# A change to a kernel

A Trainium2 kernel in Tile. Each change is traced through the code before it is run; then its result is given, and at the end why.

## The reference

~~~python
import math
import jax, jax.numpy as jnp
from jax import lax
import numpy as np
D_MODEL = 1024
BATCH = 1
SEQ = 1024
DEPTH = 2
BLOCK_Q = 128
EPS = 1e-6
MLA_HEADS = 6
MLA_Q_LORA = 384
MLA_KV_LORA = 256
MLA_NOPE = 64
MLA_ROPE = 32
MLA_V = 64
ROPE_THETA = 10000.0
DSA_HEADS = 5
DSA_DIM = 64
IDX_HEADS = 8
IDX_DIM = 64
DSA_TOPK = 256
SB_HEADS = 5
SB_DIM = 64
REL_BUCKETS = 32
REL_MAX_DIST = 128
D_FF = -(-8 * D_MODEL // (3 * 256)) * 256
PLE_DIM = 256
MIX_WIDTH = MLA_HEADS * MLA_V + DSA_HEADS * DSA_DIM + SB_HEADS * SB_DIM
IN_SPLITS = (MLA_Q_LORA, MLA_KV_LORA, MLA_ROPE,
             DSA_HEADS * DSA_DIM, DSA_DIM, DSA_DIM,
             IDX_HEADS * IDX_DIM, IDX_DIM, IDX_HEADS,
             SB_HEADS * SB_DIM, SB_HEADS * SB_DIM, SB_HEADS * SB_DIM)
D_IN = sum(IN_SPLITS)
kernel_name = "hybrid_mla_dsa_stickbreak_trunk"
def rms_norm(x, g):
    xf = x.astype(jnp.float32)
    y = xf * lax.rsqrt(jnp.mean(xf * xf, axis=-1, keepdims=True) + EPS)
    return (y * g.astype(jnp.float32)).astype(x.dtype)
def apply_rope(x, pos):
    half = x.shape[-1] // 2
    inv = ROPE_THETA ** (-jnp.arange(half, dtype=jnp.float32) / half)
    ang = pos.astype(jnp.float32)[:, None] * inv[None, :]
    cos = jnp.cos(ang)[None, :, None, :].astype(x.dtype)
    sin = jnp.sin(ang)[None, :, None, :].astype(x.dtype)
    x1, x2 = x[..., :half], x[..., half:]
    return jnp.concatenate([x1 * cos - x2 * sin, x1 * sin + x2 * cos], axis=-1)
def t5_bucket(dist):
    max_exact = REL_BUCKETS // 2
    d = jnp.maximum(dist, 1).astype(jnp.float32)
    large = max_exact + (jnp.log(d / max_exact) / math.log(REL_MAX_DIST / max_exact)
                         * (REL_BUCKETS - max_exact)).astype(jnp.int32)
    large = jnp.minimum(large, REL_BUCKETS - 1)
    return jnp.where(dist < max_exact, dist, large)
def mixer_block(q0, pos, mla_q, mla_k, mla_v, dsa_q, dsa_k, dsa_v,
                idx_q, idx_k, idx_w, sb_q, sb_k, sb_v, rel_bias, topk):
    B = mla_q.shape[0]
    sl = lambda a: lax.dynamic_slice_in_dim(a, q0, BLOCK_Q, axis=1)
    qpos = q0 + jnp.arange(BLOCK_Q, dtype=jnp.int32)
    causal = pos[None, :] <= qpos[:, None]
    strict = pos[None, :] < qpos[:, None]
    s = jnp.einsum('bqhd,bkhd->bhqk', sl(mla_q), mla_k).astype(jnp.float32) * (MLA_NOPE + MLA_ROPE) ** -0.5
    s = jnp.where(causal[None, None], s, -jnp.inf)
    pr = jax.nn.softmax(s, axis=-1).astype(mla_v.dtype)
    o_mla = jnp.einsum('bhqk,bkhd->bqhd', pr, mla_v).reshape(B, BLOCK_Q, MLA_HEADS * MLA_V)
    ilog = jnp.einsum('bqhd,bkd->bqhk', sl(idx_q), idx_k) * IDX_DIM ** -0.5
    isc = jnp.einsum('bqhk,bqh->bqk', jax.nn.relu(ilog), sl(idx_w)).astype(jnp.float32)
    isc = jnp.where(causal[None], isc, -jnp.inf)
    _, sel = lax.top_k(isc, topk)
    valid = sel <= qpos[None, :, None]
    gather = jax.vmap(lambda a, i: a[i])
    kg = gather(dsa_k, sel)
    vg = gather(dsa_v, sel)
    bias = rel_bias[t5_bucket(jnp.maximum(qpos[None, :, None] - sel, 0))]
    a = (jnp.einsum('bqhd,bqjd->bhqj', sl(dsa_q), kg).astype(jnp.float32) * DSA_DIM ** -0.5
         + jnp.transpose(bias, (0, 3, 1, 2)).astype(jnp.float32))
    a = jnp.where(valid[:, None], a, -jnp.inf)
    pa = jax.nn.softmax(a, axis=-1).astype(vg.dtype)
    o_dsa = jnp.einsum('bhqj,bqjd->bqhd', pa, vg).reshape(B, BLOCK_Q, DSA_HEADS * DSA_DIM)
    z = jnp.einsum('bqhd,bkhd->bhqk', sl(sb_q), sb_k).astype(jnp.float32) * SB_DIM ** -0.5
    m = strict[None, None]
    l1m = jnp.where(m, jax.nn.log_sigmoid(-z), 0.0)
    suffix = lax.cumsum(l1m, axis=3, reverse=True) - l1m
    w = jnp.where(m, jnp.exp(jax.nn.log_sigmoid(z) + suffix), 0.0).astype(sb_v.dtype)
    o_sb = jnp.einsum('bhqk,bkhd->bqhd', w, sb_v).reshape(B, BLOCK_Q, SB_HEADS * SB_DIM)
    return jnp.concatenate([o_mla, o_dsa, o_sb], axis=-1)
def setup_inputs(seed: int = 0) -> dict:
    key = jax.random.key(seed)
    ks = jax.random.split(key, 18)
    f32 = jnp.float32
    nrm = lambda k, shape, scale: jax.random.normal(k, shape, f32) * scale
    gain = lambda k, shape: 1.0 + 0.05 * jax.random.normal(k, shape, f32)
    return {
        "x": nrm(ks[0], (BATCH, SEQ, D_MODEL), 1.0),
        "p": nrm(ks[1], (DEPTH, BATCH, SEQ, PLE_DIM), 1.0),
        "w_in": nrm(ks[2], (DEPTH, D_MODEL, D_IN), D_MODEL ** -0.5),
        "attn_norm": gain(ks[3], (DEPTH, D_MODEL)),
        "mla_q_norm": gain(ks[4], (DEPTH, MLA_Q_LORA)),
        "mla_w_uq": nrm(ks[5], (DEPTH, MLA_Q_LORA, MLA_HEADS * (MLA_NOPE + MLA_ROPE)), MLA_Q_LORA ** -0.5),
        "mla_kv_norm": gain(ks[6], (DEPTH, MLA_KV_LORA)),
        "mla_w_ukv": nrm(ks[7], (DEPTH, MLA_KV_LORA, MLA_HEADS * (MLA_NOPE + MLA_V)), MLA_KV_LORA ** -0.5),
        "rel_bias": nrm(ks[8], (REL_BUCKETS, DSA_HEADS), 0.5),
        "w_o": nrm(ks[9], (DEPTH, MIX_WIDTH, D_MODEL), MIX_WIDTH ** -0.5),
        "ffn_norm": gain(ks[10], (DEPTH, D_MODEL)),
        "w_gate": nrm(ks[11], (DEPTH, D_MODEL, D_FF), D_MODEL ** -0.5),
        "w_up": nrm(ks[12], (DEPTH, D_MODEL, D_FF), D_MODEL ** -0.5),
        "w_down": nrm(ks[13], (DEPTH, D_FF, D_MODEL), D_FF ** -0.5),
        "ple_norm": gain(ks[14], (DEPTH, D_MODEL)),
        "w_ple_gate": nrm(ks[15], (DEPTH, D_MODEL, D_MODEL), D_MODEL ** -0.5),
        "w_ple_proj": nrm(ks[16], (DEPTH, PLE_DIM, D_MODEL), PLE_DIM ** -0.5),
        "final_norm": gain(ks[17], (D_MODEL,)),
    }
def reference(x, p, w_in, attn_norm, mla_q_norm, mla_w_uq, mla_kv_norm, mla_w_ukv,
              rel_bias, w_o, ffn_norm, w_gate, w_up, w_down, ple_norm, w_ple_gate,
              w_ple_proj, final_norm):
    B, S, _ = x.shape
    n_blk = S // BLOCK_Q
    topk = min(DSA_TOPK, S // 4)
    pos = jnp.arange(S, dtype=jnp.int32)
    offsets = [int(o) for o in np.cumsum(IN_SPLITS)[:-1]]
    starts = jnp.arange(n_blk, dtype=jnp.int32) * BLOCK_Q
    h = x
    for i in range(DEPTH):
        hn = rms_norm(h, attn_norm[i])
        proj = hn @ w_in[i]
        (c_q, c_kv, k_rope, dq, dk, dv, iq, ik, iw, sq, sk, sv) = jnp.split(proj, offsets, axis=-1)
        q = (rms_norm(c_q, mla_q_norm[i]) @ mla_w_uq[i]).reshape(B, S, MLA_HEADS, MLA_NOPE + MLA_ROPE)
        q = jnp.concatenate([q[..., :MLA_NOPE], apply_rope(q[..., MLA_NOPE:], pos)], axis=-1)
        kv = (rms_norm(c_kv, mla_kv_norm[i]) @ mla_w_ukv[i]).reshape(B, S, MLA_HEADS, MLA_NOPE + MLA_V)
        kr = apply_rope(k_rope[:, :, None, :], pos)
        mla_k = jnp.concatenate([kv[..., :MLA_NOPE],
                                 jnp.broadcast_to(kr, (B, S, MLA_HEADS, MLA_ROPE))], axis=-1)
        mla_v = kv[..., MLA_NOPE:]
        dsa_q = dq.reshape(B, S, DSA_HEADS, DSA_DIM)
        idx_q = iq.reshape(B, S, IDX_HEADS, IDX_DIM)
        idx_w = iw * IDX_HEADS ** -0.5
        sb_q = sq.reshape(B, S, SB_HEADS, SB_DIM)
        sb_k = sk.reshape(B, S, SB_HEADS, SB_DIM)
        sb_v = sv.reshape(B, S, SB_HEADS, SB_DIM)
        blocks = lax.map(lambda q0: mixer_block(q0, pos, q, mla_k, mla_v, dsa_q, dk, dv,
                                                idx_q, ik, idx_w, sb_q, sb_k, sb_v,
                                                rel_bias, topk), starts)
        mix = jnp.transpose(blocks, (1, 0, 2, 3)).reshape(B, S, MIX_WIDTH)
        h = h + mix @ w_o[i]
        hf = rms_norm(h, ffn_norm[i])
        h = h + (jax.nn.silu(hf @ w_gate[i]) * (hf @ w_up[i])) @ w_down[i]
        g = jax.nn.sigmoid(rms_norm(h, ple_norm[i]) @ w_ple_gate[i])
        h = h + g * (p[i] @ w_ple_proj[i])
    return rms_norm(h, final_norm)
_drawn_inputs = setup_inputs
def setup_inputs(seed=0):
    import zlib
    import numpy as np
    out = dict(_drawn_inputs(seed))
    spreads = {}
    factors = {'mla_q_norm': 8.0, 'mla_kv_norm': 6.962, 'ple_norm': 5.027}
    for name, (base, spread) in spreads.items():
        noise = np.random.default_rng([zlib.crc32(name.encode()), seed]).standard_normal(out[name].shape)
        drawn = base * np.exp(spread * noise) if base else spread * noise
        out[name] = __import__('jax').numpy.asarray(drawn.astype(out[name].dtype))
    for name, factor in factors.items():
        out[name] = (out[name] * factor).astype(out[name].dtype)
    return out
~~~

## The kernel

This version passes the check below. Parts that the changes do not touch are left out, as marked.

~~~python
import math
from contextlib import ExitStack, contextmanager
import concourse.bass as bass
import concourse.tile as tile
from concourse import mybir
from concourse._compat import with_exitstack
F32 = mybir.dt.float32
R = mybir.dt.float32r
BF = mybir.dt.bfloat16
I32 = mybir.dt.int32
AF = mybir.ActivationFunctionType
ALU = mybir.AluOpType
AX = mybir.AxisListType
T = 1024
D = 1024
DT = D // 128
NT = T // 128
DEPTH = 2
HALF = 512
# ... lines 20 to 30 left out
D_IN = 2664
FIRST = ((O_DQ + 256, O_DQ + 320), (O_IK, O_IK + 64))
MIX_ORDER = (6, 7, 0, 1, 2, 3, 4, 5)
TC_ARGS = {"schedule_with_timeline_sim": True}
MANUAL = {mybir.EngineType.PE}
TOPK_RATE = (1.1, 1.2)
BUBBLE = 6
NORM_LATER = 1
PTS, AS, VS = 2, 2, 2
WR, WH, WL, ACTS, TMPS, MIXS = 3, 2, 2, 26, 3, 2
FASTEST = 0.3
CUT = 3
PIECE = 256
VAL_AT = 6
STEP_W, STEPS = (4.0, 1.0), (220, 380)
SPARSE_W = 1.0
NORM_AT = (8, 5)
BIAS_AT = 60
DELAY, PAUSE = 24, 6
AHEAD, EVAC = -3000, -1000
LAG = (3, 3)
DENSE = {"in": 1188, "full": 2622, "last": 2028}
ATT = (256, 500, 356, 400)
TOPK_W = (51, 157)
def f32(ap):
    return ap.bitcast(F32)
def weave(main, side, main_total, side_total, finished, clock):
    credit, left, side_left = 0.0, float(main_total), float(side_total)
    for w in main:
        credit += w * min(side_left / max(left, 1.0), FASTEST)
        while credit > 0:
            v = next(side, -1)
            if v is None:
                credit = 0.0
            elif v < 0:
                side_left = credit = 0.0
            else:
                credit -= v
                side_left = max(side_left - v, 0.0)
        left -= w
    idle = 0
    while not finished():
        idle = idle + 1 if next(side, 0) is None else 0
        clock[0] += 10000 * (idle == 1)
        assert idle < 3
@with_exitstack
def trunk(ctx: ExitStack, tc, x, p, w_in, attn_norm, mla_q_norm, mla_w_uq, mla_kv_norm, mla_w_ukv,
          rel_bias, w_o, ffn_norm, w_gate, w_up, w_down, ple_norm, w_ple_gate, w_ple_proj, final_norm,
          rope, buckets, swap, out):
    nc = tc.nc
    PE, ACT, DVE, POOL = nc.tensor, nc.scalar, nc.vector, nc.gpsimd
    def pool(name, bufs=1, **kw):
        return ctx.enter_context(tc.tile_pool(name=name, bufs=bufs, **kw))
    const = pool("const")
    wp = pool("wp", 2)
    dp = pool("dp", 2)
# ... lines 87 to 93 stand in the diff
    def S_tile():
        return psS.tile([128, 2, HALF], F32, name="S")
    def T_tile():
        return psT.tile([128, HALF], F32, name="T")
    def D_tile():
        return psD.tile([128, HALF], F32, name="D")
    def act_tile(dt=R):
        return dp.tile([128, HALF], dt, name="act", bufs=ACTS)
    def h_tile():
        return dp.tile([128, HALF], F32, name="h", bufs=8)
    def spare_tile(m):
        if m < 6:
            return ap.tile([128, T], F32, name="P" if m < 4 else "A", bufs=4 if m < 4 else 2)[:, :HALF]
        if m == 6:
            return ap.tile([128, T], F32, name="kraw")[:, :HALF]
        return ap.tile([128, NT, 64], F32, name="vraw").rearrange("p t c -> p (t c)")
    def tmp_tile(dt=F32):
        return dp.tile([128, HALF], dt, name="tmp", bufs=TMPS)
    def stage_tile(dt=F32):
        return dp.tile([128, HALF], dt, name="stg", bufs=3)
    def rr_tile():
        return dp.tile([128, HALF], F32, name="rr", bufs=3)
    identF = const.tile([128, 128], F32, name="identF")
    POOL.memset(identF, 0.0)
    POOL.affine_select(identF, identF, pattern=[[-1, 128]], compare_op=ALU.not_equal, fill=1.0,
                       base=0, channel_multiplier=1)
    identB = const.tile([128, 128], BF, name="identB")
    DVE.tensor_copy(identB, identF)
    flipF = tmp_tile()[:, :128]
    POOL.memset(flipF, 0.0)
    POOL.affine_select(flipF, flipF, pattern=[[1, 128]], compare_op=ALU.not_equal, fill=1.0,
                       base=-127, channel_multiplier=1)
    flipR = const.tile([128, 128], R, name="flipR")
    DVE.tensor_copy(flipR, flipF)
    maskF = tmp_tile()[:, :128]
    POOL.memset(maskF, 0.0)
    POOL.affine_select(maskF, maskF, pattern=[[-1, 128]], compare_op=ALU.is_ge, fill=NEG,
                       base=0, channel_multiplier=1)
    maskC = const.tile([128, 128], BF, name="maskC")
    DVE.tensor_copy(maskC, maskF)
    maskS = const.tile([128, 128], BF, name="maskS")
    POOL.memset(maskS, 0.0)
    POOL.affine_select(maskS, maskS, pattern=[[-1, 128]], compare_op=ALU.is_gt, fill=NEG,
                       base=0, channel_multiplier=1)
    ones = const.tile([128, 1], F32, name="ones")
    DVE.memset(ones, 1.0)
    zeros = const.tile([128, 128], F32, name="zeros")
    DVE.memset(zeros, 0.0)
    s_q = const.tile([128, 1], F32, name="s_q")
    DVE.memset(s_q, 0.125)
    s_qk = const.tile([128, 1], F32, name="s_qk")
    DVE.memset(s_qk, 1.0)
    DVE.memset(s_qk[:64], 0.125)
    swp = const.tile([104, 128], F32, name="swp")
    def split_w(raw, hi, lo, *order):
        if order:
# ... lines 150 to 175 left out
    def load_x(half):
        xt = []
        for c in range(2):
            xt.append([])
            for t in range(4):
                r = slice((half * 4 + t) * 128, (half * 4 + t + 1) * 128)
                a = act_tile(F32)
                nc.sync.dma_start(a, x[0, r, c * HALF:(c + 1) * HALF])
                xt[c].append(a)
            if half == 0 and c == 0:
# ... lines 186 to 227 left out
        (px, wx, mx, done), (py, wy, my) = x, y()
# ... lines 229 to 243 left out
    class Norm:
        def __init__(self, n, gain=None, scale=1.0):
            self.n, self.gain, self.scale = n, gain, scale
            self.acc = self.sums = self.rep = None
            self.res, self.pending, self.i = [], [], 0
        def tile(self, src):
            d, self.i = self.i, self.i + 1
            late = self.i > self.n - 2
            if self.gain is not None:
                g = self.gain[:, d:d + 1]
                hi, lo = act_tile(), act_tile()
                with priority(AHEAD if late else EVAC):
                    ACT.activation(hi, src, AF.Copy, scale=g)
                    DVE.scalar_tensor_tensor(lo, src, g, f32(hi), op0=ALU.mult, op1=ALU.subtract)
                self.res.append((hi, lo))
            if self.sums is not None:
                return
            if d == 0:
                self.acc = rr_tile()
                ACT.activation(self.acc, src, AF.Square)
            else:
                with priority(AHEAD if late else 0):
                    sq = tmp_tile()
                    ACT.activation(sq, src, AF.Square)
                    (DVE if late else POOL).tensor_tensor(self.acc, self.acc, sq, op=ALU.add)
# ... lines 269 to 275 left out
        def rstd(self):
            if self.sums is not None:
                ps = self.sums
            else:
                ps = T_tile()
                for t in range(4):
                    PE.matmul(ps[:, t:t + 1], self.acc[:, t * 128:(t + 1) * 128], ones, start=True, stop=True)
            with priority(AHEAD):
# ... lines 284 to 289 left out
                for _ in range(3):
# ... lines 291 to 293 left out
                if self.scale != 1.0:
                    DVE.tensor_scalar(y, y, self.scale, None, op0=ALU.mult)
            return y
        def replicate(self, factor=None):
            ps = T_tile()
# ... lines 299 to 319 left out
    h_d = {i: scratch(f"h{i}", DT, 128, HALF) for i in range(2)}
    sc = {}
    for L in range(DEPTH):
        for i in range(2):
            k = (L, i)
            sc["iq", k] = [scratch(f"iq{L}{i}{j}", 128, HALF) for j in range(4)]
            sc["dq", k] = [scratch(f"dq{L}{i}{j}", 128, HALF) for j in range(3)]
            sc["dk", k] = scratch(f"dk{L}{i}", 64, HALF)
            sc["kr", k] = scratch(f"kr{L}{i}", 32, HALF)
            sc["sb", k] = [scratch(f"sb{L}{i}{j}", 128, HALF) for j in range(SB_H)]
            sc["v", k] = [scratch(f"v{L}{i}{j}", 128, 2, 4, 64) for j in range(3)]
            sc["mq", k] = [scratch(f"mq{L}{i}{j}", 128, HALF) for j in range(MLA_H)]
            sc["mk", k] = [scratch(f"mk{L}{i}{j}", 128, HALF) for j in range(3)]
            sc["mv", k] = [scratch(f"mv{L}{i}{j}", 128, 2, 4, 64) for j in range(3)]
            sc["mix", k] = [scratch(f"mix{L}{i}{j}", 128, HALF) for j in range(DT)]
# ... lines 335 to 337 left out
    def store(dst, src, *key):
        nc.sync.dma_start(dst, src)
        stored[key] = clock[0]
    def values(X, dst, *key):
        ps = T_tile()
# ... lines 343 to 346 left out
        store(dst, v.rearrange("p (h t c) -> p h t c", h=2, t=4), *key)
    def in_projection(L, half, norm, h):
        k = (L, half)
        hn = norm.res
        norm.start(*NORM_AT)
        for d in range(DT):
            nc.sync.dma_start(h_d[half][d], h[d])
        def weights(cols):
            return first_w.pop() if first_w else load_cols([w_in[L, :, a:b] for a, b in cols], DT)
        def evacuate(ps, X, scale=1.0, to=None, then=None):
            m = ps.shape[0]
            def f():
                with priority(EVAC):
                    DVE.scalar_tensor_tensor(X[:m], ps, scale, norm.rep[:m], op0=ALU.mult, op1=ALU.mult)
                if to is not None:
                    kind, j = to
                    store(sc[kind, k][j], X, kind, k, j)
                if then is not None:
                    then()
            norm.when(f)
        def proj(X, cols, *a):
            w = weights(cols)
            ps = D_tile()
# ... lines 370 to 372 left out
        def rotated_keys(X=X):
            ps = T_tile()
            PE.matmul(ps, swp, X[:104], start=True, stop=True)
            cs = tmp_tile()
            nc.sync.dma_start(cs, rope[:, half * HALF:(half + 1) * HALF])
# ... lines 378 to 381 left out
            store(sc["kr", k], kr[64:96], "kr", k)
        def index_weights(X=X):
            ps = T_tile()
# ... lines 385 to 389 left out
        def then(X=X):
            store(sc["dk", k], X[:64], "dk", k)
            after(4, index_weights)
            after(8, rotated_keys)
        px, wx = D_tile(), weights(FIRST)
        py, wy = D_tile()[:104], weights(((O_DK, O_DK + 64), (O_KR, O_KR + 32), (O_IW, O_IW + 8)))
# ... lines 396 to 418 left out
        nq.start(6, 16, rope[:, half * HALF:(half + 1) * HALF])
        for j in range(2):
            yield from proj(stage_tile(), [(O_DQ + 128 * j, O_DQ + 128 * j + 128)], s_q, ("dq", j))
        for j in range(3):
            w = load_cols([mla_w_ukv[L, :, 256 * j:256 * j + 256]], 2, lambda t: t.rearrange(
                "p (i g c) -> p g i c", i=2, g=2), lambda t: t.rearrange("p (g i c) -> p g i c", g=2, i=2))
            for i, kind in enumerate(("mk", "mv")):
                ps = D_tile()
# ... lines 427 to 430 left out
                if kind == "mk":
                    store(sc["mk", k][j], X, "mk", k, j)
                else:
                    after(VAL_AT, lambda X=X, j=j: values(X, sc["mv", k][j], "mv", k, j))
        for hh in range(MLA_H):
# ... lines 436 to 439 left out
            ps = D_tile()
# ... lines 441 to 444 left out
            store(sc["mq", k][hh], X, "mq", k, hh)
        tick(99)
    def layer_rest(L, half):
        k = (L, half)
        mix = {}
        final = L == DEPTH - 1 and half == 1
        for i, j in enumerate(MIX_ORDER):
            if i >= 4:
                a = tmp_tile()
            elif final:
                if i % 2 == 0:
                    pair = ap.tile([128, 2, HALF], F32, name="PT", bufs=PTS)
# ... lines 457 to 465 left out
        norm = Norm(DT, gains["ffn", L])
        def weights(m):
            return load_cols([w_o[L, :, m * 128:(m + 1) * 128]], DT)
        def add(m, ps):
            hm = spare_tile(m) if final else h_tile()
            nc.sync.dma_start(hm, h_d[half][m])
# ... lines 472 to 474 left out
            norm.tile(hm)
        px, wx, py = D_tile(), weights(0), D_tile()
        yield from gemm_pair((px, wx, 0, lambda: add(0, px)), lambda: (py, weights(1), 0), mix, MIX_ORDER, CUT)
        add(1, py)
        for m in range(2, DT):
            w, ps = weights(m), D_tile()
            yield from gemm(ps, w, mix, MIX_ORDER)
            add(m, ps)
        ffn, norm = norm, Norm(DT, gains["ple", L])
# ... lines 484 to 486 left out
        def embedding(pr, j):
            ps = T_tile()
# ... lines 489 to 493 left out
        def down(fs, act):
            def add(m, ps):
                with priority(EVAC):
                    DVE.tensor_add(h[m], h[m], ps)
                if fs[-1] == FT - 1:
                    norm.tile(h[m])
            def weights(m):
                return load_cols([w_down[L, fs[0] * 128:(fs[-1] + 1) * 128, m * 128:(m + 2) * 128]], len(fs))
            w, px, py = weights(0), D_tile(), D_tile()
# ... lines 503 to 505 left out
            for m in range(2, DT):
                if m % 2 == 0:
                    w = weights(m)
                ps = D_tile()
                yield from gemm(ps, w, act, range(len(fs)), m0=(m % 2) * 128)
                add(m, ps)
        for g0 in range(0, FT, FG):
            fs = range(g0, min(g0 + FG, FT))
            act = []
            if fs[-1] == FT - 1:
                pr = wp.tile([128, 4, PLE], F32, name="wr", bufs=WR)
                nc.sync.dma_start(pr, p[L, 0, half * HALF:(half + 1) * HALF].rearrange("(t p) c -> p t c", p=128))
            for f in fs:
# ... lines 519 to 522 left out
                pg = D_tile()
                G, t = tmp_tile(), tmp_tile()
                def gate(pg=pg, G=G, t=t):
                    with priority(EVAC):
                        DVE.tensor_mul(G, pg, ffn.rep)
                        ACT.activation(t, G, AF.Tanh, scale=0.5)
                        DVE.scalar_tensor_tensor(t, t, 1.0, G, op0=ALU.add, op1=ALU.mult)
                        POOL.tensor_tensor(t, t, ffn.rep, op=ALU.mult)
                pu = D_tile()
# ... lines 532 to 550 left out
        ple, last = norm, L == DEPTH - 1
        norm = Norm(DT, None if last else gains["attn", L + 1])
        ple.start(*NORM_AT)
        yield BUBBLE
        def embed(m, g):
            nonlocal wj
            if m % 2 == 0:
                raw = stage_tile()
                nc.sync.dma_start(raw.rearrange("p (k c) -> p k c", k=2),
                                  w_ple_proj[L, :, m * 128:(m + 2) * 128].rearrange("(k p) c -> p k c", p=128))
                wj = split_w(raw, stage_tile(R), stage_tile(R))
            ps = D_tile()
            yield from gemm(ps, [w.rearrange("p (k c) -> p k c", k=2) for w in wj], pT, range(2), m0=(m % 2) * 128)
            with priority(EVAC):
                DVE.scalar_tensor_tensor(g, g, 1.0, ps, op0=ALU.add, op1=ALU.mult)
                DVE.scalar_tensor_tensor(h[m], g, 0.5, h[m], op0=ALU.mult, op1=ALU.add)
            norm.tile(h[m])
            if last:
                ACT.activation(h[m], h[m], AF.Copy, scale=gains["final"][:, m:m + 1])
        wj = None
        gates = []
        def gate(pg):
            g = tmp_tile()
            gates.append(g)
            def f():
                with priority(EVAC):
                    DVE.tensor_mul(g, pg, ple.rep)
                    ACT.activation(g, g, AF.Tanh, scale=0.5)
            ple.when(f)
        def weights(m):
            return load_cols([w_ple_gate[L, :, m * 128:(m + 1) * 128]], DT)
        px, wx, py, wy = D_tile(), weights(0), D_tile(), weights(1)
        yield from gemm_pair((px, wx, 0, lambda: gate(px)), lambda: (py, wy, 0), ple.res, range(DT), CUT)
        gate(py)
        yield from embed(0, gates[0])
        for m in range(2, DT):
            w, pg = weights(m), D_tile()
            yield from gemm(pg, w, ple.res, range(DT))
            gate(pg)
            yield from embed(m - 1, gates[m - 1])
        yield from embed(DT - 1, gates[DT - 1])
        if not last:
            yield from in_projection(L + 1, half, norm, h)
            return
        def piece(t, c, tile):
            ps = tile()
            for d in range(4):
                PE.transpose(ps[:, d * 128:(d + 1) * 128], h[c * 4 + d][:, t * 128:(t + 1) * 128], identF)
            o = act_tile(F32)
            if c:
                ACT.activation(o, ps, AF.Copy, scale=norm.r[:, t:t + 1])
            else:
                DVE.tensor_scalar(o, ps, norm.r[:, t:t + 1], None, op0=ALU.mult)
            tt = half * 4 + t
            nc.sync.dma_start(out[0, tt * 128:(tt + 1) * 128, c * HALF:(c + 1) * HALF], o)
        if half == 0:
            after(4, norm.rstd)
            for i in range(8):
# ... lines 609 to 616 stand in the diff
        k = (L, half)
        nk = HALF * (half + 1)
        tiles = [4 * half + i for i in range(4)]
        itiles = [t for t in tiles if t >= 2]
        off, o = {}, 0
        for t in itiles:
# ... lines 623 to 628 stand in the diff
            t = clock[0]
            while clock[0] - t < PAUSE:
                yield None
        def halves(kind, *j):
            return [(kind, (L, i), *j) for i in range(half + 1)]
        def fetch_k(srcs):
            raw = ap.tile([128, T], F32, name="kraw")
            for i in range(half + 1):
                for r0, s in srcs((L, i)):
                    nc.sync.dma_start(raw[r0:r0 + s.shape[0], i * HALF:(i + 1) * HALF], s)
            def f():
                kh, kl = ap.tile([128, T], R, name="kh"), ap.tile([128, T], R, name="kl")
                split(raw[:, :nk], kh[:, :nk], kl[:, :nk])
                return kh, kl
            return f
        def fetch_q(src):
            raw = ap.tile([128, HALF], F32, name="qraw")
            nc.sync.dma_start(raw[:64], src)
            nc.sync.dma_start(raw[64:], src)
            def f():
                qs = ap.tile([128, HALF], R, name="qh", bufs=2)
                ACT.copy(qs, raw)
                DVE.tensor_sub(qs[64:], raw[64:], f32(qs[64:]))
                return qs
            return f
        def fetch_v(kind, j, i2):
            raw = ap.tile([128, NT, 64], F32, name="vraw")
            n = 4 * (half + 1)
            for i in range(half + 1):
                nc.sync.dma_start(raw[:, 4 * i:4 * i + 4, :], sc[kind, (L, i)][j][:, i2])
            def f():
                V = ap.tile([128, NT, 128], R, name="V", bufs=VS)
                split(raw[:, :n], V[:, :n, :64], V[:, :n, 64:])
                return V
            return f
        def scores(t, qs, ks, extra=None):
            n = 128 * (t + 1)
# ... lines 666 to 672 stand in the diff
                    mms[1:1] = extra(t, S[:, i], n - i * w)
                for j, (o, a, b) in enumerate(mms):
                    PE.matmul(o, a, b, start=j == 0, stop=j == len(mms) - 1)
            if np_ == 1:
                return S[:, 0, :n], lambda a: a[:, :n], AX.X
            return S[:, :, :w], lambda a: a[:, :n].rearrange("p (a w) -> p a w", a=2), AX.XY
        def masked(mask):
            return lambda t, S, e: [(S[:, e - 128:e], identB, mask)]
        def P_tiles(name, bufs):
            if half:
                while True:
                    yield ap.tile([128, T], F32, name=name, bufs=bufs)
            a = ap.tile([128, 2, HALF], F32, name=name, bufs=bufs)
            yield a[:, 0]
            yield a[:, 1]
        class Chunk:
            def __init__(self, head, c, mix, row):
                self.head, self.c, self.mix, self.row = head, c, mix, row
                self.n = c + 1
                self.P, self.S, self.pt = [], [None, None], {}
            def scores(self, q):
                self.S[q] = scores(2 * self.c + q, *self.head.qk())
            def column(self, jp, jj):
                return 256 * (1 - jj if jp == self.c else jj)
            def piece(self, jp):
                ps = self.ps = T_tile()
                for jj in range(2):
                    for q in range(2):
                        j, t, o = 2 * jp + jj, 2 * self.c + q, self.column(jp, jj) + q * 128
                        if j <= t:
                            PE.transpose(ps[:, o:o + 128], self.P[q][:, j * 128:(j + 1) * 128], identF)
            def post_piece(self, jp):
                pt = self.pt[jp] = ap.tile([128, 2, HALF], R, name="PT", bufs=PTS)
                o = 128 if jp == self.c else 0
                if o:
                    ACT.copy(pt[:, :, :o], zeros.unsqueeze(1).to_broadcast([128, 2, o]))
                ACT.copy(pt[:, 0, o:], self.ps[:, o:])
                DVE.tensor_sub(pt[:, 1, o:], self.ps[:, o:], f32(pt[:, 0, o:]))
            def pv(self, jp):
                if jp == 0:
                    self.O = psO.tile([128, HALF], F32, name="O")
                pt = self.pt.pop(jp)
                for jj in range(2):
                    j, o = 2 * jp + jj, self.column(jp, jj)
                    for s in range(2):
                        PE.matmul(self.O[:, :256], self.head.V[:, j, :], pt[:, s, o:o + 256],
                                  start=j == 0 and s == 0, stop=j == 2 * self.n - 1 and s == 1)
            def out(self):
                return self.mix()[self.row:self.row + 64, (self.c % 2) * 256:(self.c % 2) * 256 + 256]
            def finish(self):
                o = sm.tile([64, 256], F32, name="o", bufs=2)
                ACT.copy(o, self.O[64:128, :256])
                DVE.tensor_add(self.out(), self.O[:64, :256], o)
        class Softmax(Chunk):
            def post_scores(self, q):
                t = 2 * self.c + q
                S, view, axis = self.S[q]
                if q == 0:
                    self.rs = self.head.sums()[:, 2 * (self.c % 2):2 * (self.c % 2) + 2]
                    self.tiles = P_tiles("P", 4)
                P = next(self.tiles)
                nm = sm.tile([128, 2], F32, name="nm")
                am = self.head.addmask
                if am is None or t < 2:
                    DVE.tensor_reduce(nm[:, 0:1], S, axis=axis, op=ALU.max, negate=True)
                    src = S
                else:
                    DVE.tensor_tensor_reduce(view(P), S, view(am(t)), 1.0, NEG, op0=ALU.add,
                                             op1=ALU.max, accum_out=nm[:, 1:2])
                    DVE.tensor_scalar(nm[:, 0:1], nm[:, 1:2], -1.0, None, op0=ALU.mult)
                    src = view(P)
                ACT.activation(view(P), src, AF.Exp, bias=nm[:, 0:1], accum_out=self.rs[:, q:q + 1])
                if q == 1:
                    DVE.reciprocal(self.rs, self.rs)
                self.P.append(P)
        class Stick(Chunk):
            def post_scores(self, q):
                S, view, _ = self.S[q]
                n = 128 * (2 * self.c + q + 1)
                if q == 0:
                    self.tiles, self.atiles = P_tiles("P", 4), P_tiles("A", 2)
                P, A = next(self.tiles), next(self.atiles)
                ACT.activation(view(A), S, AF.Sigmoid, scale=-1.0)
                ACT.activation(view(P), S, AF.Sigmoid)
                DVE.tensor_tensor_scan(A[:, :n][:, ::-1], A[:, :n][:, ::-1],
                                       zeros[:, 0:1].to_broadcast([128, n]),
                                       initial=1.0, op0=ALU.mult, op1=ALU.add)
                POOL.tensor_tensor(P[:, :n - 1], P[:, :n - 1], A[:, 1:n], op=ALU.mult)
                self.P.append(P)
        mixes, rows = {}, {}
        def mix_of(i):
            def f():
                j = i // 2
                if j not in mixes:
                    mixes[j] = ap.tile([128, HALF], F32, name="mix", bufs=MIXS)
                return mixes[j]
            return f, (i % 2) * 64
        class Head:
            addmask = v = None
            def __init__(self, kind, i, done):
                self.kind, self.i, self.done = kind, i, done
                mix, row = mix_of(i)
                self.chunks = [kind.chunk(self, c, mix, row) for c in (2 * half, 2 * half + 1)]
            def fetch_values(self):
                if self.v is not None:
                    self.fv = fetch_v(*self.v)
            def split_values(self):
                if self.v is not None:
                    self.V = self.fv()
                elif self.i > MLA_H:
                    self.V = heads[heads.index(self) - 1].V
            def sums(self):
                j = self.i // 2
                if j not in rows:
                    rows[j] = sm.tile([128, 2, 4], F32, name="rows")
                return rows[j][:, self.i % 2]
            def norm(self):
# ... lines 790 to 796 stand in the diff
                    for t in range(4):
                        PE.transpose(self.S[:n, t * 128:(t + 1) * 128],
                                     wide[:, t, :n // 64].rearrange("p h c -> p (h c)"), identF)
            def scale(self):
                if self.done and self.i // 2 in rows:
                    m = mixes[self.i // 2][:self.n]
                    DVE.tensor_mul(m, m, self.S[:self.n])
            def store(self):
                if self.done:
                    store(sc["mix", k][self.i // 2], mixes[self.i // 2], "mix", k, self.i // 2)
        class StickHead(Head):
            chunk = Stick
            def needs(self):
                j = self.i - MLA_H - DSA_H
                return halves("sb", j) + halves("v", (j + 1) // 2)
            def fetch(self):
                j = self.i - MLA_H - DSA_H
                self.v = "v", (j + 1) // 2, (j + 1) % 2
                self.f = (fetch_q(sc["sb", k][j][:64]),
                          fetch_k(lambda kk: [(0, sc["sb", kk][j][64:]), (64, sc["sb", kk][j][64:])]))
            def split(self):
                self.q, self.k = (f() for f in self.f)
            def qk(self):
                return (self.q, self.q), self.k, masked(maskS)
        class LatentHead(Head):
            chunk = Softmax
            def needs(self):
                i = self.i
                return [("mq", k, i)] + halves("mk", i // 2) + halves("kr") + halves("mv", i // 2)
            def fetch(self):
                i, r = self.i, (self.i % 2) * 64
                self.raw = ap.tile([128, HALF], F32, name="qraw")
                nc.sync.dma_start(self.raw, sc["mq", k][i])
                self.v = "mv", i // 2, i % 2
                self.f = fetch_k(lambda kk: [(0, sc["mk", kk][i // 2][r:r + 64]), (64, sc["kr", kk]),
                                             (96, sc["kr", kk])])
            def split(self):
                qh = ap.tile([128, HALF], R, name="qh", bufs=2)
                ql = ap.tile([128, HALF], R, name="ql")
                split(self.raw, qh, ql)
                kh, kl = self.f()
                self.q, self.k = (qh, qh, ql), (kh, kl, kh)
            def qk(self):
                return self.q, self.k, masked(maskC)
        class SparseHead(Head):
            chunk = Softmax
            def addmask(self, t):
                return isc[:, off[t]:off[t] + 128 * (t + 1)]
            def needs(self):
                return [("dq", k, j) for j in range(3)] + halves("dk") + halves("v", 0)
            def fetch(self):
                j = self.i - MLA_H
                r = (j % 2) * 64
                if j == 0:
                    self.v = "v", 0, 0
                    SparseHead.f = fetch_k(lambda kk: [(0, sc["dk", kk]), (64, sc["dk", kk])])
                self.fq = fetch_q(sc["dq", k][j // 2][r:r + 64])
# ... lines 854 to 862 left out
            def bias(self, t, S, e):
                if t == 0:
                    return [(S[:, :128], flipR, self.tb[:, s, 128:]) for s in range(2)]
                return [(S[:, e - 256:e], flipR, self.tb[:, s, :]) for s in range(2)]
            def qk(self):
                return (self.q, self.q), self.k, self.bias
        def indexer():
# ... lines 870 to 874 left out
            def accumulate(hh, t, S, view):
                n = 128 * (t + 1)
                rl = ap.tile([128, T], F32, name="P", bufs=4)
                ACT.activation(view(rl), S, AF.Relu)
# ... lines 879 to 893 left out
            for hh in range(IDX_H):
# ... lines 895 to 897 left out
                for i, t in enumerate(itiles):
                    S, view, _ = scores(t, (qs, qs), (kh, kl))
                    accumulate(hh, t, S, view)
# ... lines 901 to 903 left out
        def topk():
# ... lines 905 to 908 left out
            junk = ap.tile([128, T], mybir.dt.uint8, name="junk")
            def count(c, op):
                for i, t in enumerate(itiles):
                    n = 128 * (t + 1)
                    DVE.tensor_scalar(junk[:, :n], isc[:, off[t]:off[t] + n], c[:, i:i + 1], None,
                                      op0=op, op1=ALU.add, accum_out=cnt[:, i:i + 1])
                    yield 0.13 + n / 960
            DVE.memset(cand, 0)
            yield from count(cand.bitcast(F32), ALU.is_ge)
            DVE.tensor_scalar(inc, cnt, float(TOPK), None, op0=ALU.is_ge)
            DVE.tensor_scalar(inc, inc, -1.0, None, op0=ALU.mult)
            DVE.tensor_scalar(xm, inc, -1, None, op0=ALU.bitwise_xor)
            DVE.tensor_scalar(cand, xm, 1 << 30, None, op0=ALU.bitwise_xor)
            for b in range(30, -1, -1):
                yield from count(cand.bitcast(F32), ALU.is_ge)
                DVE.tensor_scalar(inc, cnt, float(TOPK), float(1 << b), op0=ALU.is_lt, op1=ALU.mult)
                DVE.scalar_tensor_tensor(cand, inc, (1 << b) >> 1, cand, op0=ALU.bitwise_xor, op1=ALU.bitwise_xor)
                yield 0.2
            thr = cand.bitcast(F32)
            yield from count(thr, ALU.is_gt)
            DVE.tensor_scalar(cnt, cnt, -1.0, float(TOPK), op0=ALU.mult, op1=ALU.add)
            for i, t in enumerate(itiles):
                n = 128 * (t + 1)
                s = isc[:, off[t]:off[t] + n]
                c = slice(i, i + 1)
                eq, cum = (ap.tile([128, T], F32, name="A", bufs=AS) for _ in range(2))
                DVE.tensor_scalar(eq[:, :n], s, thr[:, c], None, op0=ALU.is_equal)
                DVE.tensor_tensor_scan(cum[:, :n], ones.to_broadcast([128, n]), eq[:, :n], initial=0.0,
                                       op0=ALU.mult, op1=ALU.add)
                yield 2.5 * n / 960
                DVE.scalar_tensor_tensor(eq[:, :n], cum[:, :n], cnt[:, c], eq[:, :n], op0=ALU.is_le, op1=ALU.mult)
                DVE.scalar_tensor_tensor(eq[:, :n], s, thr[:, c], eq[:, :n], op0=ALU.is_gt, op1=ALU.add)
                DVE.tensor_scalar(s, eq[:, :n], -NEG, NEG, op0=ALU.mult, op1=ALU.add)
                yield 2.5 * n / 960
        yield from indexer()
        heads = [StickHead(StickHead, MLA_H + DSA_H + j, j % 2 == 0 and j > 0) for j in range(SB_H)]
        heads += [LatentHead(LatentHead, j, j % 2 == 1) for j in range(MLA_H)]
        heads += [SparseHead(SparseHead, MLA_H + j, j % 2 == 1 or j == DSA_H - 1) for j in range(DSA_H)]
        post, prod = {}, {}
        def at(d, step, f, *a):
            d.setdefault(step, []).append((f, a))
        load, first_sparse, nb = {}, None, 3 + 4 * half
        s0 = LAG[half] + 2
        for hd in heads:
            for ci, ch in enumerate(hd.chunks):
                lag = LAG[half]
                if ci == 0:
                    at(load, s0 - lag - 2, hd.fetch)
                    at(load, s0 - lag - 1, hd.split)
                    at(load, s0 - 3, hd.fetch_values)
                    at(load, s0 - 1, hd.split_values)
                    if hd.kind is SparseHead and first_sparse is None:
                        first_sparse = s0 - lag + 1
                for q in range(2):
                    at(prod, s0 - lag + q, ch.scores, q)
                    at(post, s0 - lag + q + 1, ch.post_scores, q)
# ... lines 965 to 985 stand in the diff
                while f.__name__ == "fetch" and not have(*f.__self__.needs()):
                    yield None
                f(*a)
            if step + 1 == first_sparse:
                for _ in background:
                    pass
            for f, a in sorted(post.get(step + 1, []), key=lambda fa: order[fa[0].__name__]):
                f(*a)
            credit += tk * (TOPK_RATE[0] if step < SB_H * nb else TOPK_RATE[1])
            last = next((i for i in reversed(nc.cur_bb.bb.instructions) if i.engine == DVE.engine), None)
            with tc.issue_after(last):
                while credit > 0:
                    credit -= next(background, 1e9)
            yield weights[step] * unit
    def to_features(xt, half):
        h = []
        norm = Norm(DT, gains["attn", 0])
        norm.tokens(xt)
        for d in range(DT):
            ps = D_tile()
            for t in range(4):
                PE.transpose(ps[:, t * 128:(t + 1) * 128], xt[d // 4][t][:, (d % 4) * 128:(d % 4 + 1) * 128], identF)
            if d == 0 and half == 0:
                pg = T_tile()
                PE.transpose(pg[:, :GR], gtmp[:GR, :128], identF[:GR, :GR])
                DVE.tensor_copy(gall, pg[:, :GR])
            hd = h_tile()
            if half and d % 2:
                ACT.copy(hd, ps)
            else:
                DVE.tensor_copy(hd, ps)
            h.append(hd)
            norm.tile(hd)
        return norm, h
    nc.sync.dma_start(swp, swap[:104])
    ctx.enter_context(tc.manual_schedule(engines=MANUAL))
    begin = to_features(xt, 0)
    def relative_bias():
        bk = act_tile(F32)
        nc.sync.dma_start(bk[:33, :384], buckets)
        rb = const.tile([33, DSA_H], F32, name="rb")
        DVE.memset(rb[32:33], NEG)
        nc.sync.dma_start(rb[:32], rel_bias)
        ps = T_tile()
        PE.matmul(ps[:DSA_H, :384], rb, bk[:33, :384], start=True, stop=True)
        bv = tmp_tile()
        DVE.tensor_copy(bv[:DSA_H, :384], ps[:DSA_H, :384])
        nc.sync.dma_start(tb_d, bv[:DSA_H, :384])
    def first():
        after(BIAS_AT, relative_bias)
        yield from in_projection(0, 0, *begin)
        second = to_features(load_x(1), 1)
        yield from in_projection(0, 1, *second)
    ended = []
    def heads_of_all():
        for L in range(DEPTH):
            for half in range(2):
                yield from attention(L, half)
                ended.append((L, half))
# ... lines 1045 to 1048 left out
    for _ in layer_rest(1, 1):
# ... lines 1050 to 1053 left out
def _constants():
    import numpy as np
    half = 16
    inv = np.float32(10000.0) ** (-np.arange(half, dtype=np.float32) / np.float32(half))
# ... lines 1058 to 1096 left out
~~~

## The check

Each version is built for the chip and then run in the instruction-level simulator with its race detector on. The run must end, and the outputs must be finite and agree with the reference within bounds. A version can fail by a data race, a semaphore race, a deadlock, NaN or inf, wrong values, a read of memory that it has not written, or a refusal by the build. The simulator fills memory that was never written with NaN and refuses most reads of bytes that still belong to an earlier tile. Tile gives a tile its slot at its first write; tiles of one tag take their slots in the order in which the code first writes them, while other ready work may be reordered; a deadlock over slots is found when the kernel is built. The race detector takes semaphore waits and drains, with what follows from them, as order. Queue order serves between TensorE's matmuls and transposes, except in the row-tile case below; on another engine it does not order a compute instruction's write after an earlier compute instruction's read, whatever the distance. It also counts as data races, when nothing orders them, two engines on one PSUM bank and 32-partition quadrant, reads included; two matmuls from different row tiles of one tiling mode into one bank and quadrant; and two Pool instructions in which different Q7 cores both read or both write the same 16 partitions, the cores being counted from each operand's start partition. A wait on an engine's compute instruction covers its earlier compute instructions. Most reads of SBUF or PSUM bytes last written under another tensor's name are refused, padding included.

## Change 1, to the kernel above

~~~diff
--- before.py
+++ after.py
@@ -87,7 +87,7 @@
     ap = pool("ap", 1)
     sm = pool("sm", 4)
     PS = bass.MemoryType.PSUM
-    psS, psT, psO, psD = pool("psS", 2, space=PS), pool("psT", 1, space=PS), pool("psO", 1, space=PS), pool("psD", 2, space=PS)
+    psS, psT, psO, psD = pool("psS", 1, space=PS), pool("psT", 2, space=PS), pool("psO", 1, space=PS), pool("psD", 3, space=PS)
     dram = pool("dram", 1, space=bass.MemoryType.DRAM)
     def scratch(name, *shape):
         return dram.tile(list(shape), F32, name=name)
@@ -609,8 +609,8 @@
                 after(12 + 2 * i, lambda i=i: piece(i % 4, i // 4, T_tile))
             return
         norm.rstd()
-        tiles = [S_tile()[:, i] for _ in range(2) for i in range(2)]
-        tiles += [T_tile(), psO.tile([128, HALF], F32, name="O"), D_tile(), D_tile()]
+        S = S_tile()
+        tiles = [S[:, 0], S[:, 1], T_tile(), T_tile(), psO.tile([128, HALF], F32, name="O"), D_tile(), D_tile(), D_tile()]
         for i in range(8):
             piece(i % 4, i // 4, lambda: tiles[i])
     def attention(L, half):
@@ -623,6 +623,13 @@
             off[t] = o
             o += 128 * (t + 1)
         isc = ap.tile([128, 3328], F32, name="isc")
+        if half == 0:
+            own, uses = S_tile(), [0]
+        def S_banks():
+            if half:
+                return S_tile()
+            uses[0] += 1
+            return own[:, uses[0] % 2:uses[0] % 2 + 1]
         def have(*keys):
             return all(clock[0] - stored.get(key, 1e9) >= DELAY for key in keys)
         def pause():
@@ -666,7 +673,7 @@
             w = max(n, 256)
             np_, w = (1, w) if w <= 512 else (2, w // 2)
             ql = (t % 4) * 128
-            S = S_tile()
+            S = S_banks()
             for i in range(np_):
                 mms = [(S[:, i, :w], a[:, ql:ql + 128], b[:, i * w:i * w + w]) for a, b in zip(qs, ks)]
                 if i == np_ - 1 and extra is not None:
@@ -790,7 +797,7 @@
                 j = self.i // 2
                 if self.done and j in rows:
                     self.n = n = 64 if self.i % 2 == 0 else 128
-                    self.S = S_tile()[:, 0]
+                    self.S = S_banks()[:, 0]
                     wide = sm.tile([128, 4, 2, 64], F32, name="wide", bufs=1)
                     ACT.copy(wide[:, :, :n // 64], rows[j].rearrange("p h t -> p t h")[:, :, :n // 64].unsqueeze(
                         3).to_broadcast([128, 4, n // 64, 64]))
@@ -965,21 +972,21 @@
                 for jp in range(ch.n):
                     at(prod, s0 + jp, ch.piece, jp)
                     at(post, s0 + jp + 1, ch.post_piece, jp)
-                    at(prod, s0 + jp + 1, ch.pv, jp)
-                at(post, s0 + ch.n + 1, ch.finish)
+                    at(prod, s0 + jp + 2, ch.pv, jp)
+                at(post, s0 + ch.n + 2, ch.finish)
                 if ci == 1:
-                    at(prod, s0 + ch.n + NORM_LATER - 1, hd.norm)
-                    at(post, s0 + ch.n + NORM_LATER, hd.scale)
-                    at(post, s0 + ch.n + NORM_LATER, hd.store)
+                    at(prod, s0 + ch.n + NORM_LATER, hd.norm)
+                    at(post, s0 + ch.n + NORM_LATER + 1, hd.scale)
+                    at(post, s0 + ch.n + NORM_LATER + 1, hd.store)
                 s0 += ch.n
         order = {"finish": 0, "scale": 1, "store": 2, "post_piece": 3, "post_scores": 4, "pv": 5, "norm": 6, "piece": 7,
                  "scores": 8}
         background = topk()
         tk = TOPK_W[half] / max(first_sparse - 1, 1)
         credit = 0.0
-        weights = [(STEP_W[0] + STEP_W[1] * len(prod.get(step, []))) * (1.0 if step < first_sparse else SPARSE_W) for step in range(s0 + 4)]
+        weights = [(STEP_W[0] + STEP_W[1] * len(prod.get(step, []))) * (1.0 if step < first_sparse else SPARSE_W) for step in range(s0 + 5)]
         unit = STEPS[half] / sum(weights)
-        for step in range(s0 + 4):
+        for step in range(s0 + 5):
             for f, a in sorted(prod.get(step, []), key=lambda fa: order[fa[0].__name__]):
                 f(*a)
             for f, a in load.get(step, []):
~~~

### Trace

1. The hunks in order:
- Pools: `psS` goes 2→1, `psT` 1→2, `psD` 2→3, `psO` stays at 1.
- Final output: `tiles` becomes the two banks of one S, two T, one O and three D.
- `attention`: with `half == 0`, one tile `own` is made, and `S_banks()` hands out a one-bank view of it by `uses[0] % 2`. With `half == 1` it still returns a new S tile.
- `scores` takes `S = S_banks()`.
- `Head.norm` takes `self.S = S_banks()[:, 0]`.
- Schedule: `pv`, `finish`, `norm`, `scale` and `store` each move one step later, and `weights` and the loop run to `s0 + 5`.

2. PSUM space. An S tile is [128, 2, 512] F32, so 4 KiB or two banks; T, O and D take one bank each. Before: 4+1+1+2 = 8. After: 2+2+1+3 = 8. The Trainium skill's PSUM page gives 8 banks of 2 KiB per partition, so it fits exactly.

3. Final output. `S[:, 0]` and `S[:, 1]` are [128, 512]. The list holds 1+1+2+1+3 = 8 entries, and `piece(i % 4, i // 4, lambda: tiles[i])` indexes 0 to 7. The lambda is called inside `piece` at once, so `i` is current. At most two T, one O and three D are live, equal to the bufs. Each piece is a full-bank group of its own. This closes.

4. Shapes of `S_banks` in half 0. `own[:, b:b + 1]` is [128, 1, 512]. `scores` has t ≤ 3, so n ≤ 512, `np_` = 1 and only `S[:, 0, :]` is used. `Head.norm` indexes `[:, 0]`, giving [128, 512]. The shapes are legal. `own` lives from its first write to its last reader. The next S tile is first written in attention of half 1, which `heads_of_all` runs afterwards, so the slot comes free.

5. PT slots with the later `pv`. Take a chunk at s0: `piece` jp=0 at step s0, and its `post_piece` is listed at s0+1, so it is issued at the end of step s0. jp=1 is written at the end of s0+1. Step s0+2 issues `pv(0)` first (order 5) and `post_piece(2)` at its end. Two PT tiles are live and `PTS` = 2, so this closes.

6. O, V and mix. The last `pv` is at s0+n+1. `finish` is listed at s0+n+2, hence issued in loop step s0+n+1, after it. The next chunk's `pv(0)` is at s0+n+2, so one O is enough. In half 0 a head starting at a last reads V at a+4, and the V two heads later is written at a+5, so `VS` = 2 holds. `finish` sorts before `scale` and `store` in their common step. The largest post key is F+2 for the final s0 = F, issued in loop step F+1, inside `range(s0 + 5)`.

7. Half 1 with one S slot. With a head at a, scores are at a-3, a-2, a, a+1 and `norm` is at a+3+4+1 = a+8. The next head starts at a+7 and has scores at a+8 too. PE then writes the norm's S, and the next scores wait for `scale` to release it. `scale` needs `finish`, whose `pv` matmuls are earlier in PE order. Nothing in that chain needs the waiting matmul, so no cycle is seen. These are separate tiles, so the slot release protects the data.

8. Half 0 uses one tile instead, so slot release no longer separates the uses. Question: can a bank be handed out a second time before the reader of its first use is traced? A step traces all of `prod[step]`, then the posts of `step + 1`. Three `S_banks()` calls in one prod list would return to the first bank.

9. Counting by hand. `LAG[0]` = 3, so s0 starts at 5. The chunks are c=0 (n=1) and c=1 (n=2), 3 steps per head. Head number h in the list starts at a = 5+3h. Scores: c0 q0 at a-3 = 2+3h; c0 q1 at a-2 = 3+3h; c1 q0 at (a+1)-3 = 3+3h; c1 q1 at 4+3h. So each step 3+3h has two scores calls.

10. `norm` for ci=1: (a+1)+2+1 = a+4 = 9+3h. The head h+2 has its two scores at 3+3(h+2) = 9+3h, the same step. Under the old lines `norm` fell at 8+3h, which has one scores call, so this collision is new.

11. Which heads reach it? `norm` acts only with `self.done and j in rows`. `rows` is filled by `Softmax.post_scores` through `sums()`. The five stick heads run first and put nothing into `rows`. LatentHead i=1 is h=6, done is true and j=0 is in `rows`. Its `norm` is at step 27. Head h=8 (LatentHead i=3) has c0 q1 and c1 q0 scores at step 3+24 = 27.

12. Order within step 27: `"norm": 6`, `"piece": 7`, `"scores": 8`. `norm` takes bank b and its transposes fill `self.S[:128, 0:512]` with the replicated reciprocals. Scores c0 q1 take bank 1-b. Scores c1 q0 (t=2, n=w=384) take bank b again and write columns 0 to 383 with `start=j == 0`. Only then does the post part trace `scale`, listed at (a+1)+2+2 = a+5 = 28 and so issued in loop step 27.

13. Would dependency tracking rescue it? Tile orders accesses as traced. `scale` follows both writers of bank b and is ordered after the matmul, so it reads the later data: `DVE.tensor_mul(m, m, self.S[:self.n])` multiplies mix columns 0 to 383 by head 3's scores, and only 384 to 511 by the reciprocals. All of it is written and ordered, so no race or unwritten read arises. The store then sends it to `sc["mix", k]`, which `layer_rest` multiplies by `w_o`.

14. It repeats for latent i=3 (h=8, step 33, with h=10's scores) and for later done heads while a head h+2 exists.

15. Finite or not? The scores of t=2 include `maskC` entries of NEG in columns 256 to 383, so some mix values are scaled by NEG. NEG's definition is left out. A very large one could overflow the `Square` in the next norm and give inf; a moderate one leaves finite numbers that are far off. The printed lines establish only the wrong factor.

16. Weighing. Banks, PT, O, V and the loop bounds close. The fault in steps 9 to 13 is deterministic and first met in `attention(0, 0)` at step 27: the softmax normaliser is overwritten before its use. Nothing earlier is found to stop the build or the run. The forecast is outputs that disagree with the reference, with overflow through NEG as the lesser alternative.

Verdict before the run: it gives wrong values (chance of passing: 3 in 100).

### Result

The version produced NaN or inf.

~~~text
NonfiniteError: dt.float32@h_4844_set:[[512, 128], [1, 512]]_acted has 16256 nonfinite elements, 24.8046875%
~~~

## Trying a fix

Steps 9 to 13 found it; step 15 named this lesser outcome. 16256 is 127 × 128: in columns 256 to 383 of `h`, only the first meets no masked row. `norm` needs a bank that `scores` cannot retake before `scale`; `T_tile()` gives that without another PSUM bank.

~~~diff
--- before.py
+++ after.py
@@ -798,5 +798,5 @@
                 if self.done and j in rows:
                     self.n = n = 64 if self.i % 2 == 0 else 128
-                    self.S = S_banks()[:, 0]
+                    self.S = T_tile()
                     wide = sm.tile([128, 4, 2, 64], F32, name="wide", bufs=1)
                     ACT.copy(wide[:, :, :n // 64], rows[j].rearrange("p h t -> p t h")[:, :, :n // 64].unsqueeze(
~~~

`scores` alone now alternates the two banks of `own`, at most twice a step, so its readers are traced before reuse. `norm` holds one T and the step's single `piece` the other; `psT` has two. Slot release protects the reciprocals. `scale` needs only earlier `pv` matmuls through `finish`, so no cycle is seen. PSUM stays at 8 banks. T tiles of left-out dense lines and an unseen second fault are the remaining risks. Chance of passing: 82 in 100.

The patched version passed the check.

The pass confirms that a separate tile for `norm` removes the non-finite values in the simulator; the patched version was not run on a chip. The patch cures the fault and keeps the new pools and schedule. It gives up one free T slot until `scale`, in half 1 too, where S tiles were already safe; `T_tile()` in half 0 alone was another choice. "`scale` needs only earlier `pv` matmuls" is false: it also reads `norm`'s transposes.

## Why change 1 failed

The deciding rule follows from the code and from Tile ordering accesses as traced: bytes of one tile may be overwritten for a new use only by a write that is traced after the last reader of the previous use. Before the change each use took a separate `S_tile()`, which slot release protected. `w_o` sums over partitions, so a token spoiled in one row spoils every feature. The overwrite stands in the program's order, so a chip would compute the same wrong factor.

The trace in hindsight. The trace reached the cause in steps 9 to 13, and its step numbers recount correctly. The forecast failed in step 16 and in the verdict. Step 15 rightly said "A very large one could overflow the `Square` in the next norm and give inf", but step 16 made overflow the "lesser alternative" without weighing it.

The printed code gave the test: `ACT.activation(self.acc, src, AF.Square)` overflows fp32 once a value passes about 1.8e19. NEG is the fill of `maskC`, the start value of the max in `DVE.tensor_tensor_reduce(view(P), S, view(am(t)), 1.0, NEG, ...)` and the level for rejected keys in `topk`. Such a sentinel is plausibly huge, and here it multiplied data instead of being passed through `Exp`. The printed lines do not fix its value, but they gave no ground for preferring the finite case. Whether h itself or its square overflowed first stays open.

To carry over. When separate pool tiles become hand-rotated views of one tile, count the hand-outs between each write and its last reader for every caller. If masked scores can then be used as a multiplier, test the mask value against fp32 overflow in the following square before choosing between wrong values and inf.
